# A change to a kernel

A Trainium2 kernel in raw Bass. Each change is traced through the code before it is run; then its result is given, and at the end why.

## The inputs

From the reference program:

~~~python
D_MODEL = 2048
BATCH = 1
SEQ = 256
DEPTH = 1
DEC_BATCH = 8
DEC_SEQ = 1
PAST_LEN = 2048
PAGE_SIZE = 128
N_MEM = 256
CHUNK = 128
GMLP_GROUPS = 6
GMLP_GROUP_DIM = 128
GMLP_WIDTH = GMLP_GROUPS * GMLP_GROUP_DIM
POOL_WINDOWS = (2, 4, 8, 16)
POOL_GROUPS = len(POOL_WINDOWS)
POOL_GROUP_DIM = 192
POOL_WIDTH = POOL_GROUPS * POOL_GROUP_DIM
POOL_STATE = max(POOL_WINDOWS) - 1
XA_HEADS = 4
XA_HEAD_DIM = 128
XA_WIDTH = XA_HEADS * XA_HEAD_DIM
N_BRANCHES = 3
IN_WIDTH = 2 * GMLP_WIDTH + POOL_WIDTH + XA_WIDTH + N_BRANCHES * D_MODEL
SPLITS = (GMLP_WIDTH, 2 * GMLP_WIDTH, 2 * GMLP_WIDTH + POOL_WIDTH,
          2 * GMLP_WIDTH + POOL_WIDTH + XA_WIDTH)
N_EXPERT_GROUPS = 4
EXPERTS_PER_GROUP = 8
N_EXPERTS = N_EXPERT_GROUPS * EXPERTS_PER_GROUP
TOP_K = 2
D_EXPERT = 512
EPS = 1e-6
kernel_name = "hybrid_gmlp_pool_memxattn_hmoe_step"
_drawn_inputs = setup_inputs
def setup_inputs(seed: int = 0) -> dict:
    key = jax.random.key(seed)
    ks = iter(jax.random.split(key, 48))
    f32 = jnp.float32
    def nrm(shape, scale):
        return jax.random.normal(next(ks), shape, f32) * scale
    def gain(shape):
        return 1.0 + 0.05 * jax.random.normal(next(ks), shape, f32)
    G, E = N_EXPERT_GROUPS, EXPERTS_PER_GROUP
    return {
        "x_prompt": nrm((BATCH, SEQ, D_MODEL), 1.0),
        "x_sample": nrm((DEC_BATCH, DEC_SEQ, D_MODEL), 1.0),
        "mem_prompt": nrm((BATCH, N_MEM, D_MODEL), 1.0),
        "cache_mem_k": nrm((DEPTH, DEC_BATCH, N_MEM, XA_HEADS, XA_HEAD_DIM), 1.0),
        "cache_mem_v": nrm((DEPTH, DEC_BATCH, N_MEM, XA_HEADS, XA_HEAD_DIM), 1.0),
        "state_pool": nrm((DEPTH, DEC_BATCH, POOL_STATE, POOL_WIDTH), 1.0),
        "g_mix": gain((DEPTH, D_MODEL)),
        "w_in": nrm((DEPTH, D_MODEL, IN_WIDTH), D_MODEL ** -0.5),
        "ln_v_g": gain((DEPTH, GMLP_WIDTH)),
        "ln_v_b": nrm((DEPTH, GMLP_WIDTH), 0.02),
        "w_s": nrm((DEPTH, GMLP_GROUPS, CHUNK, CHUNK), CHUNK ** -0.5),
        "b_s": gain((DEPTH, GMLP_GROUPS, CHUNK)),
        "w_pool": nrm((DEPTH, POOL_GROUPS, POOL_GROUP_DIM, POOL_GROUP_DIM), POOL_GROUP_DIM ** -0.5),
        "pool_scale": gain((DEPTH, POOL_WIDTH)),
        "g_mem": gain((DEPTH, D_MODEL)),
        "w_mkv": nrm((DEPTH, D_MODEL, 2 * XA_WIDTH), D_MODEL ** -0.5),
        "w_br_a": nrm((DEPTH, GMLP_WIDTH, D_MODEL), GMLP_WIDTH ** -0.5),
        "w_br_b": nrm((DEPTH, POOL_WIDTH, D_MODEL), POOL_WIDTH ** -0.5),
        "w_br_c": nrm((DEPTH, XA_WIDTH, D_MODEL), XA_WIDTH ** -0.5),
        "w_o": nrm((DEPTH, D_MODEL, D_MODEL), D_MODEL ** -0.5),
        "g_ffn": gain((DEPTH, D_MODEL)),
        "w_rg": nrm((DEPTH, D_MODEL, G), D_MODEL ** -0.5),
        "b_rg": nrm((DEPTH, G), 0.01),
        "w_re": nrm((DEPTH, G, D_MODEL, E), D_MODEL ** -0.5),
        "b_re": nrm((DEPTH, G, E), 0.01),
        "w_gate": nrm((DEPTH, G, E, D_MODEL, D_EXPERT), D_MODEL ** -0.5),
        "w_up": nrm((DEPTH, G, E, D_MODEL, D_EXPERT), D_MODEL ** -0.5),
        "w_down": nrm((DEPTH, G, E, D_EXPERT, D_MODEL), D_EXPERT ** -0.5),
        "g_final": gain((D_MODEL,)),
    }
def setup_inputs(seed=0):
    import zlib
    import numpy as np
    out = dict(_drawn_inputs(seed))
    spreads = {}
    factors = {'ln_v_b': 2.935, 'b_re': 8.39}
    for name, (base, spread) in spreads.items():
        noise = np.random.default_rng([zlib.crc32(name.encode()), seed]).standard_normal(out[name].shape)
        drawn = base * np.exp(spread * noise) if base else spread * noise
        out[name] = __import__('jax').numpy.asarray(drawn.astype(out[name].dtype))
    for name, factor in factors.items():
        out[name] = (out[name] * factor).astype(out[name].dtype)
    return out
~~~

## The kernel

This version passes the check below. Parts that the changes do not touch are left out, as marked.

~~~python
import concourse.bass as bass
from concourse import mybir
from contextlib import ExitStack
F32 = mybir.dt.float32
F32R = mybir.dt.float32r
BF16 = mybir.dt.bfloat16
I32 = mybir.dt.int32
ALU = mybir.AluOpType
ACT = mybir.ActivationFunctionType
AX = mybir.AxisListType
P = 128
D = 2048
KT = D // P
TP, TS = 256, 8
T = TP + TS
# ... lines 16 to 19 left out
BW = GG * P
# ... lines 21 to 24 left out
NG, NE = 4, 8
NX = NG * NE
# ... lines 27 to 31 left out
EPR = 4
ROUNDS = NX // EPR
CHUNK = 4096
CC = CHUNK // KT
FAR = 16384
N_MKV, N_Z, N_GRP = 8, 22, 8
N_OUT = N_Z + 8 * N_GRP
N_UNIT = N_MKV + N_OUT + KT
PIECES = 2
# ... lines 41 to 43 left out
Z_O = Z_G + 6 * N_GRP
Z_END = Z_O + 16
EARLY = (2, 3, 1, 9, 4)
CPR = 24
CREDIT = 8
PAIRS = CPR // 2
PAIR_SLOT = [4, 3, 0, 1, 2] * 2 + [0, 1]
HIGH_FIRST = (True, False, False, False, True)
# ... lines 52 to 57 stand in the diff
LAST_PAIR = 7
JOINT, QUARTER = 4, 4
WARM = 11
FIRST_PARTS = tuple((q, n, n + 1024) for q in range(3) for n in (0, 1024)) + ((3, 0, 2048),)
K_JOINT = KT - JOINT
_n = 0
def _span(count):
    global _n
    _n += count
    return _n - count
# ... lines 68 to 95 left out
SLOT = 3 * P
LG = 36
TURNS = 12
TURNED_AHEAD = 9
# ... lines 100 to 102 left out
def branch_kernel(nc, io, outs):
# ... lines 104 to 107 left out
    with ctx:
        def sb(name, n, dt=F32):
            return ctx.enter_context(nc.sbuf_tensor(name, [P, n], dt))
        def sem(name):
            return ctx.enter_context(nc.semaphore(name))
# ... lines 113 to 117 left out
        ident = sb("ident", P)
        small = sb("small", 304)
        npass_i = sb("npass_i", 1, I32)
        bank = [ctx.enter_context(nc.psum_tensor(f"bank{i}", [P, 512], F32)) for i in range(8)]
# ... lines 122 to 132 left out
        first = view(ring, 0, QUARTER, KT * P)
# ... lines 134 to 143 left out
        at = 0
        xs_rows, squares = view(side, 0, D), view(side, D, D)
        hcol = view(x_all, 0, KT, SLOT)
# ... lines 147 to 151 left out
        lgT = view(side, 4 * SLOT, SLOT)
        fold = view(side, 5 * SLOT, LG)
        at = 4096
# ... lines 155 to 211 left out
        pair = [view(ring, 0, 2 * CHUNK), view(ring, UNIT0, 2 * CHUNK), view(trunk, 0, 2 * CHUNK),
                view(side, 4096, 2 * CHUNK), view(side, 12544, 2 * CHUNK)]
        def place(c):
            s = PAIR_SLOT[c // 2]
            return s, ((c % 2 == 1) != HIGH_FIRST[s]) * CHUNK
        stage = view(trunk, 2 * CHUNK, CHUNK)
        def words(c, n0, n1, first):
            if first and c == STAGED:
                return stage[:, n0:n1]
            s, at = place(FIRST_PLACE[c] if first else c)
# ... lines 222 to 227 stand in the diff
                at -= CHUNK // 4
            return pair[s][:, at + n0:at + n1]
        def weights(c, jj, e, first):
            return words(c, jj * (CHUNK // 2) + e * DE, jj * (CHUNK // 2) + (e + 1) * DE, first)
# ... lines 232 to 235 left out
        at = 2048
# ... lines 237 to 243 left out
        ones = nc.alloc_sbuf_tensor_at("ones", [P, P], BF16, offset=arena + 4 * (SIDE0 + at + P // 2))
        sel4 = nc.alloc_sbuf_tensor_at("sel4", [P, P], BF16, offset=arena + 4 * (SIDE0 + at + P))
        tri, ones, sel4 = tri[:, :], ones[:, :], sel4[:, :]
# ... lines 247 to 249 left out
        lg = view(side, at, 3, 36)
# ... lines 251 to 258 left out
        spare = view(side, 3072, CHUNK // 4)
        at = 2 * CHUNK
# ... lines 261 to 266 left out
        npf = view(ring, at, 2)
        at += 2
        assert at <= UNIT0, at
        at = 12288
# ... lines 271 to 278 left out
        at = 12544 + 2 * CHUNK
        wr = view(side, at, KT, 36)
        lgb = view(side, at + 576, 36)
# ... lines 282 to 290 left out
        xgT = view(side, 0, KT, P)
# ... lines 292 to 298 left out
        gains, gmixc, gmemc, gffnr = view(small, 0, 60), view(small, 0, KT), view(small, 16, KT), view(small, 32, KT)
# ... lines 300 to 302 left out
        one_d, slot_rms = view(small, 230, 1), view(small, 234, 1)
        ssm, ssx, ssh = view(small, 60, 2), view(small, 62, 3), view(small, 65, 3)
        eps_col, ssf, ss_most = view(small, 244, 1), view(small, 245, 3), view(small, 248, 3)
        ssh4 = view(small, 259, 3, 4)
        rm, rx, rh = view(small, 68, 2), view(small, 70, 3), view(small, 73, 3)
# ... lines 308 to 315 left out
        full = [sem(f"pair{i}_full") for i in range(5)]
        second_in, last_in = [sem(f"second{q}_in") for q in range(PAIRS - 1)], sem("last_in")
        x_in, xt_in = [sem("x0_in"), sem("x1_in")], sem("xt_in")
        first_in = [sem(f"first{i}_in") for i in range(len(FIRST_PARTS))]
# ... lines 320 to 328 left out
        aux_ready, aux_done = sem("aux_ready"), sem("aux_done")
        br_ready, merged = sem("br_ready"), sem("merged")
# ... lines 331 to 338 left out
        sq_blk, sq_added, h_sqrt, sq_ready, wr_ok, sq_zero, ss_ready = (
            sem("sq_blk"), sem("sq_added"), sem("h_sqrt"), sem("sq_ready"), sem("wr_ok"), sem("sq_zero"), sem("ss_ready"))
        turned, rows_in, pos_ready = sem("turned"), sem("rows_in"), sem("pos_ready")
# ... lines 342 to 353 left out
        tri_ok, sel_ready, np_ready = sem("tri_ok"), sem("sel_ready"), sem("np_ready")
        e_used, p_ready, p_step, silu_done, h_ready, y_ready = (
            sem("e_used"), sem("p_ready"), sem("p_step"), sem("silu_done"), sem("h_ready"), sem("y_ready"))
# ... lines 357 to 362 stand in the diff
        y_final, ya_final, fin_ready, fin_sq = (
            sem("y_final"), sem("ya_final"), sem("fin_ready"), sem("fin_sq"))
        def raw_count(n, g=0):
# ... lines 366 to 368 left out
        def pair_fills(q):
            return sum(16 for k in range(q + 1) if PAIR_SLOT[k] == PAIR_SLOT[q])
        def round_fills(q):
            return sum(16 for k in range(PAIRS) if PAIR_SLOT[k] == PAIR_SLOT[q])
        units_v = dense_units.rearrange("m p n -> p m n")
        chunk_v = expert_chunks.rearrange("r c p n -> p c r n")
        pair_v = expert_chunks.rearrange("r (q t) p n -> r q (t p n)", t=2).rearrange("r q (p m) -> p q r m", p=P)
# ... lines 376 to 380 left out
        def _(sp):
# ... lines 382 to 385 left out
            for i, (q, n0, n1) in enumerate(FIRST_PARTS):
                sp.dma_start(first[:, q, n0:n1], first_rows[:, q, n0:n1]).then_inc(first_in[i], 16)
            for b in range(2):
                sp.sem_inc(raw_full[b], 16)
# ... lines 390 to 405 left out
            for n in range(6 - N_MKV, N_Z + 2):
# ... lines 407 to 447 left out
                if n == 15:
                    values_load(2)
                    values_load(3)
                    sp.wait_ge(aux_ready, A_SS + 1)
# ... lines 452 to 457 left out
            with sp.Fori(0, N_GRP - 1) as g:
                for u in range(2, 10):
                    sp.wait_ge(*lo_after(N_Z + u - 2, g))
                    if u == 6:
                        sp.sem_inc(sp_step, 1)
                    unit_load(sp, bass.ds(g * 8 + (N_MKV + N_Z + u - 2), 1), u % 2)
            def words_of(c, n0, n1, round_of, signal, first=False):
# ... lines 465 to 470 stand in the diff
                if c % 2 == 0 and pair_fills(c // 2) > 16:
                    sp.wait_ge(full[PAIR_SLOT[c // 2]], pair_fills(c // 2) - 16)
                if c < CPR - 1:
                    one_load(c, slice(0, 1), True)
                else:
                    words_of(c, 0, CHUNK // 2, slice(0, 1), last_in, True)
                    sp.sem_inc(quarter_full, 16)
                    words_of(c, CHUNK // 2, CHUNK, slice(0, 1), half_full, True)
            def pair_load(q, round_of, quarters=False):
                s = PAIR_SLOT[q]
                if q < PAIRS - 1:
                    sp.sem_inc(second_in[q], 16)
                    sp.dma_start(pair[s].rearrange("p (o n) -> p o n", o=1), pair_v[:, q, round_of, :]).then_inc(full[s], 16)
                else:
                    one_load(2 * q, round_of)
                    words_of(2 * q + 1, 0, CHUNK // 2, round_of, last_in)
                    if quarters:
                        words_of(2 * q + 1, CHUNK // 2, 3 * CHUNK // 4, round_of, half_full)
                        words_of(2 * q + 1, 3 * CHUNK // 4, CHUNK, round_of, quarter_full)
                    else:
                        sp.sem_inc(quarter_full, 16)
                        words_of(2 * q + 1, CHUNK // 2, CHUNK, round_of, half_full)
            for n in range(N_OUT - 6, N_OUT + 16):
                next_unit(N_MKV + n)
                if n == N_OUT - 6:
                    sp.wait_ge(aux_done, A_PL + 6)
                    sp.dma_start(wr, router_cols).then_inc(router_in, 16)
# ... lines 498 to 504 stand in the diff
                if n >= N_OUT:
# ... lines 506 to 511 stand in the diff
                words_of(c, half * (CHUNK // 2), (half + 1) * (CHUNK // 2), slice(0, 1), signal, True)
            sp.wait_ge(joint_used, 1)
# ... lines 514 to 517 left out
            sp.wait_ge(full[PAIR_SLOT[5]], pair_fills(5) - 16)
            half_load(10, 1, full[PAIR_SLOT[5]])
            sp.wait_ge(*lo_after(N_OUT + 15))
            half_load(5, 1, second_in[2])
# ... lines 522 to 525 left out
            half_load(STAGED, 1, full[PAIR_SLOT[STAGED // 2]])
            first_load(8)
            def pair_after(q, p, base, of_round, quarters=False):
                if p is not None:
                    sp.wait_ge(e_used, base + (p + 1))
                pair_load(q, of_round, quarters)
            def ones_after(q, p, base, of_round):
                for i in range(2):
                    if p is not None:
                        sp.wait_ge(e_used, base + (p + i))
                    one_load(2 * q + i, of_round)
            def first_after(c, p):
                sp.wait_ge(e_used, CREDIT + (p + 1))
# ... lines 539 to 547 stand in the diff
                first_after(c, c - 11 if c < 17 else c - 10)
            for c in (21, 22, 23):
                first_after(c, c - 6)
            for q, p in ((0, 12), (1, 14), (4, 20), (2, 22), (3, 23)):
                pair_after(q, p, CREDIT, slice(1, 2))
            sp.wait_ge(np_ready, 1)
            npass = sp.value_load(npass_i[0:1, 0:1], min_val=1, max_val=9)
            with sp.Fori(0, npass) as k:
                with sp.Fori(1, ROUNDS - 1) as r:
                    at = k * (ROUNDS * CPR) + r * CPR + CREDIT
# ... lines 558 to 561 left out
                last = k * (ROUNDS * CPR) + ((ROUNDS - 1) * CPR + CREDIT)
# ... lines 563 to 591 left out
        def _(pool):
            nc.gpsimd.memset(ident[:, :], 0.0).then_inc(pool_chain, 1)
# ... lines 594 to 609 left out
            pool.wait_ge(aux_ready, A_SO + 1)
            nc.gpsimd.memset(hcol[:, :, T:SLOT], 0.0).then_inc(x_zero, 1)
            pool.wait_ge(x_zero, 1)
            pool.wait_ge(gfin_in, 16)
            nc.gpsimd.tensor_copy(hcol[:, :, TP + G0], g_cols).then_inc(extra_cols, 1)
            pool.wait_ge(router_in, 48)
            nc.gpsimd.memset(side[:, 0:4 * SLOT], 0.0).then_inc(sq_zero, 1)
            nc.gpsimd.tensor_tensor(wr, wr, gffnr.unsqueeze(2).to_broadcast([P, KT, 36]), ALU.mult).then_inc(wr_ok, 1)
            pool.wait_ge(br_ready, 2 * N_GRP)
            pool.wait_ge(merged, 2 + 2 * N_GRP)
            nc.gpsimd.memset(lgT, 0.0).then_inc(lt_ok, 1)
            nc.gpsimd.tensor_tensor(fold, ident[:, 0:LG], ident[:, 64:64 + LG], ALU.add).then_inc(lt_ok, 1)
# ... lines 622 to 627 left out
            nc.gpsimd.memset(ones, 1.0).then_inc(pool_chain, 1)
# ... lines 629 to 650 left out
            for i, (k0, k1) in enumerate(((0, K_JOINT), (K_JOINT, KT))):
                pool.wait_ge(z_done, Z_O + k1)
                G.tensor_copy(hcol[:, k0:k1, TP + S0:TP + S0 + TS], hcol[:, k0:k1, TP:T]).then_inc(extra_cols, 1)
# ... lines 654 to 684 left out
        def _(act):
# ... lines 686 to 709 left out
            def first_high(b, q):
                js, signal = slice(4 * q, 4 * q + 4), (first_hi, 1) if q < 3 else (hi_done, PIECES)
# ... lines 712 to 759 left out
            def column_squares(k):
# ... lines 761 to 764 left out
                nc.scalar.activation(out, hcol[:, k, 0:T], ACT.Square).then_inc(sq_blk, 1)
# ... lines 766 to 781 left out
            def probs_columns(hd):
                act.wait_ge(ht_ready, hd + 1)
                if hd >= 2:
                    act.wait_ge(aux_ready, A_HO[hd - 2] + 1)
                nc.scalar.activation(PpT_flat[hd % 2], bank[7][:, :], ACT.Copy).then_inc(ht_done, 1)
# ... lines 787 to 789 left out
            def take_q(n):
                next_hi(n)
                nc.scalar.activation(qT[:, n - Z_Q, :], take_z(n)[:, 0:T], ACT.Copy).then_inc(z_done, 1)
            def take_p(n):
                next_hi(n)
                nc.scalar.activation(pT[:, n - Z_P, PAD:PAD + T], take_z(n)[:, 0:T], ACT.Copy).then_inc(z_done, 1)
# ... lines 796 to 807 left out
            nc.scalar.activation(rm, ssm, ACT.Sqrt, scale=1.0 / D, bias=eps_col).then_inc(mem_sqrt, 1)
# ... lines 809 to 825 left out
            nc.scalar.activation(lvar, lvar, ACT.Sqrt).then_inc(ln_sqrt, 1)
# ... lines 827 to 834 left out
            def gate_unit(g, u):
                used = (z_ready, g * 6 + (Z_G + u + 1)) if u < 6 else (br_ready, g * 2 + (u - 5))
                split_hi(u % 2, raw_count(N_Z + u + 2, g), used)
                if u < 2:
                    act.wait_ge(merged, g * 2 + (u + 1))
                if u < 6:
                    nc.scalar.activation(sg[:, u % 2, u // 2, :], bank[u % 2][:, 0:T], ACT.Sigmoid).then_inc(z_done, 1)
            def branch_high(i):
                j0, j1 = BR_PARTS[i]
                nc.scalar.activation(br_hi[:, j0:j1, :], brT[:, j0:j1, :], ACT.Copy).then_inc(br_hi_done, 1)
# ... lines 845 to 852 left out
            with act.Fori(1, N_GRP) as g:
                for u in range(8):
                    gate_unit(g, u)
            nc.scalar.activation(rm, rm, ACT.Sqrt)
            act.wait_ge(sq_zero, 1)
# ... lines 858 to 863 stand in the diff
                column_squares(k)
            act.wait_ge(lg_ready, KT // 2)
            act.wait_ge(lt_ok, 1)
            nc.scalar.activation(lgT[64:64 + LG, 0:T], bank[7][64:64 + LG, 0:T], ACT.Copy).then_inc(lgt_ready, 1)
            act.wait_ge(ss_ready, 1)
            nc.scalar.activation(rh, bank[4][:, 0:3], ACT.Sqrt, bias=eps_col).then_inc(h_sqrt, 1)
            def take_rows(i):
                act.wait_ge(turned, i + 1)
                nc.scalar.activation(x_all[:, i * 512:(i + 1) * 512], bank[i % 4][:, :], ACT.Copy).then_inc(rows_in, 1)
            for i in range(TURNED_AHEAD + 1):
                take_rows(i)
            act.wait_ge(lg_exp_in, 1)
# ... lines 876 to 881 stand in the diff
            act.wait_ge(e_used, CREDIT + STAGED + 1)
            for t in range(2):
                nc.scalar.activation(acc2[:, t, :].rearrange("p (j c) -> p j c", c=P), xr[:, t, :, :], ACT.Copy).then_inc(acc_ready, 1)
            act.wait_ge(np_ready, 1)
            npass = act.value_load(npass_i[0:1, 0:1], min_val=1, max_val=9)
            with act.Fori(0, npass) as k:
                with act.Fori(0, ROUNDS) as r:
                    it = k * ROUNDS + r
                    act.wait_ge(e_used, it * CPR + (CREDIT + 8))
                    nc.scalar.activation(hs, bank[0][:, :], ACT.Silu, scale=slot_rms).then_inc(silu_done, 1)
                    for n in range(4):
                        act.wait_ge(e_used, it * CPR + (CREDIT + 18 + 2 * n))
                        if n:
                            act.wait_ge(sq_done, it * 9 + (3 * n + 1))
                        nc.scalar.activation(y[:, n % 2, :], bank[2 + n][:, :], ACT.Copy).then_inc(y_ready, 1)
# ... lines 897 to 907 left out
            for t, (p0, p1, _, _) in enumerate(ACC):
# ... lines 909 to 912 left out
                nc.scalar.activation(rx[p0:p1, t:t + 1], ssf[p0:p1, t:t + 1], ACT.Sqrt,
                                     bias=ss_most[p0:p1, t:t + 1]).then_inc(f_sqrt, 1)
            act.wait_ge(f_rms, 2)
            nc.scalar.activation(acc2[:, 1, 1024:1536], acc2[:, 1, 1024:1536], ACT.Copy, scale=rx[:, 1:2]).then_inc(ya_final, 1)
            act.wait_ge(f_rms, 3)
            nc.scalar.activation(acc(2, 0, 1536), acc(2, 0, 1536), ACT.Copy, scale=rx[S0:S0 + TS, 2:3]).then_inc(ya_final, 1)
        @block.vector
        def _(dve):
# ... lines 921 to 925 left out
            def take(job):
                dve.wait_ge(aux_ready, job + 1)
# ... lines 928 to 932 left out
            V.memset(one_d, 1.0 / D).then_inc(pad_ok, 1)
            V.memset(eps_col, EPS).then_inc(ss_zero, 1)
            V.memset(small[:, 288:296], 1.0).then_inc(sq_done, 1)
            V.memset(rx, 1.0).then_inc(merged, 2)
            V.memset(rm, 1.0).then_inc(e_used, CREDIT)
# ... lines 938 to 948 left out
            def root_diag(root, i0, i1):
                link(V.reciprocal(r_all[:, i0:i1], r_all[:, i0:i1]))
                dve.wait_ge(id_ok, 1)
                for i in range(i0, i1):
                    V.tensor_scalar(diag[:, i, :], ident[:, :], r_all[:, i:i + 1], None, ALU.mult).then_inc(dg0_ready, 1)
# ... lines 954 to 967 left out
            def first_low(b, q):
                dve.wait_ge(*((first_hi, 2 * q + b + 1) if q < 3 else (hi_done, PIECES * (b + 1))))
                js, signal = slice(4 * q, 4 * q + 4), (first_lo, 1) if q < 3 else (lo_done, PIECES)
                V.tensor_tensor(w_lo[b][:, js, :], first_raw[b][q], w_hi[b][:, js, :], ALU.subtract).then_inc(*signal)
# ... lines 972 to 1164 left out
            def merge(g, b):
# ... lines 1166 to 1168 left out
                dve.wait_ge(br_ready, g * 2 + (b + 1))
                dve.wait_ge(merged, g * 2 + 2 + b)
# ... lines 1171 to 1180 left out
                V.tensor_tensor(mg_f[:, lo_cols], gp[:, 0, :], mg_f[:, hi_cols], ALU.subtract).then_inc(merged, 1)
# ... lines 1182 to 1194 left out
            def add_residual(k):
                ps = bank[k % 2] if k < K_JOINT + 2 else bank[2 + k % 2]
                dve.wait_ge(z_ready, Z_O + k + 1)
                V.tensor_tensor(hcol[:, k, 0:T], hcol[:, k, 0:T], ps[:, 0:T], ALU.add).then_inc(z_done, 1)
# ... lines 1199 to 1218 left out
            V.tensor_tensor(sq_last[:, 0:T], hcol[:, KT - 1, 0:T], hcol[:, KT - 1, 0:T], ALU.mult).then_inc(sq_ready, 1)
            dve.wait_ge(lg_ready, KT // 2)
            dve.wait_ge(lt_ok, 1)
            V.tensor_copy(lgT[0:LG, 0:T], bank[7][0:LG, 0:T]).then_inc(lgt_ready, 1)
            dve.wait_ge(router_in, 48)
            dve.wait_ge(tri_ok, 6)
            dve.wait_ge(h_sqrt, 1)
            link(V.reciprocal(rh, rh))
            dve.wait_ge(lgs_ready, 1)
            for t in range(3):
                ins = V.scalar_tensor_tensor(out=lg[:, t, :], in0=bank[5][:, t * LG:(t + 1) * LG], scalar=rh[:, t:t + 1], in1=lgb,
                                             op0=ALU.mult, op1=ALU.add)
            link(ins)
            def over(a, n):
                return a.unsqueeze(2).to_broadcast([P, 3, n])
            def ranks(vals, n, out):
                d, ahead = (v.rearrange("p t i j -> p t (i j)")[:, :, 0:n * n].rearrange("p t (i j) -> p t i j", j=n) for v in (beats, duel))
# ... lines 1236 to 1238 left out
                link(V.tensor_reduce(out, ahead, AX.X, ALU.add))
            gl = lg[:, :, 0:NG]
# ... lines 1241 to 1244 left out
            link(V.tensor_tensor(t32, lg[:, :, NG:36].rearrange("p t (g e) -> p t g e", g=NG),
# ... lines 1246 to 1262 left out
                                cidx.unsqueeze(1).to_broadcast([P, EPR, CAP]), ALU.is_equal).then_inc(p_step, 1)
            dve.wait_ge(first_turned, 1)
            V.tensor_scalar(xgT[:, 0, :], bank[7][:, 0:P], gffnr[:, 0:1], None, ALU.mult).then_inc(first_taken, 1)
            link(V.tensor_copy(pos[:, :, 0:NX], ps_pos))
            dve.wait_ge(tot_ready, 1)
            V.tensor_reduce(npf[:, 0:1], bank[4][:, 0:NX], AX.X, ALU.max).then_inc(aux_done, 1)
            dve.wait_ge(aux_done, A_E + 1)
            link(V.tensor_scalar(thr2, thr, npf[:, 0:1], None, ALU.is_lt))
            link(V.tensor_reduce(npf[:, 1:2], thr2, AX.X, ALU.add))
            V.tensor_copy(npass_i[:, :], npf[:, 1:2]).then_inc(np_ready, 1)
            dve.wait_ge(aux_ready, A_E + 1)
            V.tensor_scalar(xgT[:, 1, :], bank[5][:, 0:P], gffnr[:, 1:2], None, ALU.mult).then_inc(first_taken, 1)
            def slot_hot(places, count):
                V.tensor_tensor(P01, places.unsqueeze(3).to_broadcast([P, 3, EPR, CAP]),
                                cidx.unsqueeze(1).unsqueeze(1).to_broadcast([P, 3, EPR, CAP]), ALU.is_equal).then_inc(p_step, 1)
                dve.wait_ge(p_step, count)
            def slot_weights(e0):
                V.tensor_tensor(Pw, P01, combx[:, :, e0].unsqueeze(3).to_broadcast([P, 3, EPR, CAP]), ALU.mult).then_inc(p_ready, 1)
            def take_gather(q, base, job):
                dve.wait_ge(aux_ready, base + (A_E + job + 1))
                V.tensor_tensor(xgT[:, 2 * q:2 * q + 2, :], bank[7 - job % 2][:, 0:2 * P].rearrange("p (j t) -> p j t", j=2),
                                gffnr[:, 2 * q:2 * q + 2].unsqueeze(2).to_broadcast([P, 2, P]), ALU.mult).then_inc(aux_done, 1)
            link(V.tensor_scalar(pos[:, :, NX:NX + EPR], pos[:, :, 0:EPR], -float(CAP), None, ALU.add))
            dve.wait_ge(np_ready, 1)
            npass = dve.value_load(npass_i[0:1, 0:1], min_val=1, max_val=9)
            with dve.Fori(0, npass) as k:
                with dve.Fori(0, ROUNDS) as r:
                    it = k * ROUNDS + r
                    def add(n, job):
                        for t, (p0, p1, _, _) in enumerate(ACC):
                            dve.wait_ge(aux_ready, it * JPR + (A_E + job + t + 1))
                            xv = acc(t, n * 512, (n + 1) * 512)
                            V.tensor_tensor(xv, xv, like(t, bank[7 - (job + t) % 2][p0:p1, :]), ALU.add).then_inc(aux_done, 1)
                    for q in range(1, 8):
# ... lines 1297 to 1302 left out
                        dve.wait_ge(aux_ready, it * JPR + (A_E + q + 1))
# ... lines 1304 to 1308 left out
                    for t, (p0, p1, _, _) in enumerate(ACC):
                        dve.wait_ge(aux_ready, it * JPR + (A_E + JOB_LATE + t + 1))
                        V.tensor_copy(acc(t, 3 * 512, D), like(t, bank[2 + t][p0:p1, :])).then_inc(aux_done, 1)
                    dve.wait_ge(e_used, it * CPR + (CREDIT + SPARED + 1))
                    dve.wait_ge(aux_ready, it * JPR + (A_E + JOB_PW + 1))
# ... lines 1314 to 1322 left out
                    dve.wait_ge(e_used, it * CPR + (CREDIT + 16))
                    V.scalar_tensor_tensor(out=h.rearrange("s j p -> s (j p)"), in0=bank[1][:, :], scalar=slot_rms, in1=hs,
                                           op0=ALU.mult, op1=ALU.mult).then_inc(h_ready, 1)
                    dve.wait_ge(aux_ready, it * JPR + (A_E + JOB_H + 1))
# ... lines 1327 to 1363 left out
        def _(pe):
# ... lines 1365 to 1479 left out
            for t, (t0, cnt) in enumerate(TILES):
                for i in range(2):
# ... lines 1482 to 1484 left out
                    ins.then_inc(aux_ready, 1)
# ... lines 1486 to 1494 left out
            sample_scores(ss, 6, TS).then_inc(aux_ready, 1)
# ... lines 1496 to 1504 left out
            ins.then_inc(aux_ready, 1)
# ... lines 1506 to 1514 left out
            sample_values(so, 6, TS).then_inc(aux_ready, 1)
# ... lines 1516 to 1521 left out
            tr(ps[:, 0:P], so_sb, ident[:, :]).then_inc(aux_ready, 1)
# ... lines 1523 to 1526 left out
            for t in range(2):
                for i in range(2):
# ... lines 1529 to 1532 left out
                    ins.then_inc(aux_ready, 1)
# ... lines 1534 to 1536 left out
            ins.then_inc(aux_ready, 1)
            for n in range(18, N_Z):
                blk(n)
            def pooled():
# ... lines 1541 to 1543 left out
                for k in (0, 3):
# ... lines 1545 to 1549 left out
                    mm(low[:, 0:T], block[0, 1][0:half], d[1][0:half], start=False, stop=True).then_inc(aux_ready, 1)
# ... lines 1551 to 1553 left out
                    mm(mid[half:P, 0:T], block[1, 2][:, half:P], d[2], start=False, stop=True).then_inc(aux_ready, 2)
# ... lines 1555 to 1557 left out
            def branches(g):
                pe.wait_ge(br_split, 3)
                for b in range(2):
                    pe.wait_ge(merged, g * 2 + (b + 1))
# ... lines 1562 to 1564 left out
                    ins.then_inc(br_ready, 1)
# ... lines 1566 to 1570 left out
            with pe.Fori(1, N_GRP) as g:
# ... lines 1572 to 1574 left out
            pe.wait_ge(merged, 2 * N_GRP)
            def logits(m):
                for i in range(2):
                    k = 2 * m + i
                    pe.wait_ge(z_done, Z_O + k + 1)
                    ins = mm(bank[7][64 * i:64 * i + LG, 0:T], wr[:, k, :], hcol[:, k, 0:T], start=m == 0, stop=m == KT // 2 - 1)
                ins.then_inc(lg_ready, 1)
            def beside(k):
                def rows(j):
# ... lines 1584 to 1589 stand in the diff
            pe.wait_ge(x_zero, 1)
            for k in range(K_JOINT):
                three_products(z(Z_O + k), k % 2, mg_hi, mg_lo, 0, KT, lo_after(N_OUT + k),
                               beside(k)).then_inc(z_ready, 1)
            for u in range(JOINT):
                b, lo = u % 2, lo_after(N_OUT + K_JOINT + u)
                for i in range(JOINT):
# ... lines 1597 to 1602 left out
                    for jj in range(QUARTER):
# ... lines 1604 to 1616 left out
            def turn(i):
                if i in (0, 9):
                    pe.wait_ge(extra_cols, 2 + i // 9)
                if i >= 4:
                    pe.wait_ge(rows_in, i - 3)
                for b in range(4):
                    k, t = divmod(4 * i + b, 3)
                    ins = tr(bank[i % 4][:, b * P:(b + 1) * P], hcol[:, k, t * P:(t + 1) * P], ident[:, :])
                ins.then_inc(turned, 1)
            def square_sums(part, last=False):
                for t in range(3):
                    ins = mm(bank[4][:, t:t + 1], part[:, t * P:(t + 1) * P], one_d, start=False, stop=last and t == 2)
                return ins
            pe.wait_ge(sq_added, KT - 2)
            square_sums(sq_sum)
            logits(KT // 2 - 1)
            pe.wait_ge(sq_ready, 1)
            square_sums(sq_last, True).then_inc(ss_ready, 1)
            pe.wait_ge(lgt_ready, 2)
            pe.wait_ge(lt_ok, 2)
            for t in range(3):
                ins = mm(bank[5][:, t * LG:(t + 1) * LG], lgT[0:64 + LG, t * P:(t + 1) * P], fold[0:64 + LG, :], start=True, stop=True)
            ins.then_inc(lgs_ready, 1)
            for i in range(TURNED_AHEAD):
                turn(i)
            pe.wait_ge(sel_ready, 2)
            pe.wait_ge(tri_ok, 6)
            ps = bank[6]
            mm(ps[:, 0:3 * NX], tri, sel4[:, 0:3 * NX], start=True, stop=False)
            for u in range(2):
                ins = mm(ps[:, (u + 1) * NX:3 * NX].rearrange("p (t x) -> p t x", x=NX), ones,
                         self_[:, u, :].unsqueeze(1).to_broadcast([P, 2 - u, NX]), start=False, stop=u == 1)
            ins.then_inc(pos_ready, 1)
            for u in range(3):
                ins = mm(bank[4][:, 0:NX], ones, self_[:, u, :], start=u == 0, stop=u == 2)
            ins.then_inc(tot_ready, 1)
            turn(TURNED_AHEAD)
            pe.wait_ge(rows_in, 2)
            def gather(q, base, job):
                pe.wait_ge(aux_done, base + (A_E + job - 1))
                ps = bank[7 - job % 2]
                for jj in range(2):
                    for t in range(3):
                        n = (P, P, KS)[t]
                        ins = mm(ps[:, jj * P:(jj + 1) * P], xr[0:n, t, 2 * q + jj, :], P01f[0:n, t, :],
                                 start=t == 0, stop=t == 2)
                ins.then_inc(aux_ready, 1)
# ... lines 1664 to 1667 left out
                return ins
            def gather_roots(b):
                for t in range(3):
                    n = TILES[t][1]
                    ins = mm(bank[b][:, 2 * P:2 * P + 1], P01f[0:n, t, :], rh[0:n, t:t + 1], start=t == 0, stop=t == 2)
                return ins
            for jj, (b, signal) in enumerate(((7, first_turned), (5, aux_ready))):
                for t in range(3):
                    pe.wait_ge(p_step, t + 1)
                    n = (P, P, KS)[t]
                    ins = mm(bank[b][:, 0:P], xr[0:n, t, jj, :], P01f[0:n, t, :], start=t == 0, stop=t == 2)
                ins.then_inc(signal, 1)
            pe.wait_ge(half0_full, 48)
            pe.wait_ge(rows_in, 9)
            pe.wait_ge(first_taken, 1)
            def blocks(v):
                return v.rearrange("p (j c) -> p j c", c=P)
            def expert_round(it, first):
# ... lines 1686 to 1688 left out
                def scatter_late():
                    pe.wait_ge(y_ready, it * 4 + 1)
                    if first:
                        for t, (_, _, _, cnt) in enumerate(ACC):
                            mm(blocks(bank[2 + t][0:cnt, :]), ident[:, 0:cnt], xr[:, t, 12:16, :], start=True, stop=True).then_inc(aux_ready, 1)
                        return
                    for t, (_, _, t0, cnt) in enumerate(ACC):
                        mm(bank[2 + t][0:cnt, :], PwT[:, t0:t0 + cnt], y[:, 1, :], start=False,
                           stop=True).then_inc(aux_ready, 1)
# ... lines 1698 to 1705 left out
                def scatter(n):
                    for t, (_, _, t0, cnt) in enumerate(ACC):
# ... lines 1708 to 1710 left out
                        mm(ps[0:cnt, :], PwT[:, t0:t0 + cnt], y[:, n % 2, :], start=True, stop=True).then_inc(aux_ready, 1)
                for c in range(CPR):
                    if first and c in (3, 4):
                        turn(TURNED_AHEAD + c - 2)
                    if first and 1 <= c < 8:
                        pe.wait_ge(rows_in, (6 * c + 5) // 4 + 1)
                    if 1 <= c < 8:
                        pe.wait_ge(aux_done, it * JPR + (A_E + c))
                        gather_row(2 * c, 7).then_inc(even_turned, 1)
                        ins = gather_row(2 * c + 1, 6)
# ... lines 1721 to 1726 stand in the diff
                        pe.wait_ge(late_half, 32 * HALVED)
                    if c == 8:
                        ps = eaux(JOB_PW)
                        pe.wait_ge(p_ready, it + 1)
                        for t, (t0, cnt) in enumerate(TILES):
                            ins = tr(ps[:, t0:t0 + cnt], Pwf[0:cnt, t, :], ident[0:cnt, 0:cnt])
                        ins.then_inc(aux_ready, 1)
# ... lines 1734 to 1757 left out
                    if c == 16:
# ... lines 1759 to 1762 left out
                        ins.then_inc(aux_ready, 1)
                        pe.wait_ge(aux_done, it * JPR + (A_E + JOB_H + 1))
                    if c % 2 == 0:
                        pe.wait_ge(full[PAIR_SLOT[c // 2]], it * round_fills(c // 2) + pair_fills(c // 2))
                    elif c < CPR - 1:
                        pe.wait_ge(second_in[c // 2], it * 16 + 16)
                    elif c == CPR - 1:
                        pe.wait_ge(last_in, it * 16 + 16)
                    for jj in range(2):
                        if jj and c == 0 and first:
                            pe.wait_ge(first_taken, 2)
                        elif jj and c < 8:
                            pe.wait_ge(aux_done, it * JPR + (A_E + c + 1))
                        if jj and c == CPR - 1:
                            last_columns(2)
                            for half, arrived in enumerate((half_full, quarter_full)):
                                pe.wait_ge(arrived, it * 16 + 16)
                                part = words(c, (2 + half) * (CHUNK // 4), (3 + half) * (CHUNK // 4), first)
                                part = part.rearrange("p (e n) -> p e n", e=EPR)
# ... lines 1782 to 1797 left out
                    ins.then_inc(e_used, 1)
# ... lines 1799 to 1824 left out
        both = out[:, 2 * q:2 * q + 2][:, order].transpose(0, 2, 1, 3)
# ... lines 1826 to 1831 left out
def pack_units(w_mkv, w_in, w_br_a, w_br_b, w_br_c, w_o):
# ... lines 1833 to 1852 left out
    last = wo[:, K_JOINT * P:].reshape(JOINT, QUARTER, P, JOINT, P)
# ... lines 1854 to 1868 left out
def pool_blocks(w_pool):
    import numpy as np
    full = np.zeros((BW, BW), np.float32)
# ... lines 1872 to 1884 left out
    both = np.concatenate([np.asarray(w_rg)[0], np.asarray(w_re)[0].transpose(1, 0, 2).reshape(D, NX)], axis=1)
# ... lines 1886 to 1891 left out
    arrays, ins, outs = {}, [], []
# ... lines 1893 to 1916 left out
~~~

## The check

Each version is built for the chip and then run in the instruction-level simulator with its race detector on. The run must end, and the outputs must be finite and agree with the reference within bounds. A version can fail by a data race, a semaphore race, a deadlock, NaN or inf, wrong values, a read of memory that it has not written, or a refusal by the build. The simulator fills memory that was never written with NaN and refuses most reads of bytes that still belong to an earlier tile.

## Change 1, to the kernel above

~~~diff
--- before.py
+++ after.py
@@ -52,6 +52,7 @@
 SINGLES = 10
 STAGED = 6
 SPARED, SHIFTED = 11, (11, 12, 13)
+PARKED = ((5, 128, 384), (6, 272, 240), (7, 264, 248), (4, 360, 152))
 FIRST_PLACE = {c: c for c in range(6)} | {c: c - 1 for c in range(7, 11)} | {c: c - 11 for c in range(11, 21)} | {21: 4, 22: 5, 23: 6}
 FREED_BY = {5: 1, 6: 3, 7: 5, 8: 7, 9: 9, 10: 15, 11: 17}
 AHEAD = {0: None, 1: None, 2: 21, 3: 23, 4: None}
@@ -222,6 +223,10 @@
             if first and c in SHIFTED:
                 if n1 <= CHUNK // 4 and c == SPARED:
                     return spare[:, n0:n1]
+                if n1 <= CHUNK // 2 and c == SPARED:
+                    return pair[s][:, at + CHUNK // 4 + n0:at + CHUNK // 4 + n1]
+                if c == SPARED:
+                    at -= CHUNK // 4
                 if n1 <= CHUNK // 4:
                     s, at = place(FIRST_PLACE[c - 1])
                     at += CHUNK
@@ -357,6 +362,7 @@
         sq_done, f_var, f_sqrt, f_rms = sem("sq_done"), sem("f_var"), sem("f_sqrt"), sem("f_rms")
         cidx_step, half_full, quarter_full, spread_ok = sem("cidx_step"), sem("half_full"), sem("quarter_full"), sem("spread_ok")
         tot_ready, half_used, late_half = sem("tot_ready"), sem("half_used"), sem("late_half")
+        park_in, parked, unparked = sem("park_in"), sem("parked"), sem("unparked")
         g_ready, g_taken, half0_full = sem("g_ready"), sem("g_taken"), sem("half0_full")
         first_turned, first_taken = sem("first_turned"), sem("first_taken")
         even_turned, even_taken = sem("even_turned"), sem("even_taken")
@@ -465,6 +471,9 @@
                 at = place(c)[1]
                 src = chunk_v[:, c, round_of, n0:n1] if c // 2 == PAIRS - 1 else pair_v[:, c // 2, round_of, at + n0:at + n1]
                 sp.dma_start(words(c, n0, n1, first).rearrange("p (o n) -> p o n", o=1), src).then_inc(signal, 16)
+            def chunk_half(c, n0, n1):
+                at = place(c)[1]
+                return pair_v[:, c // 2, 0:1, at + n0:at + n1]
             def one_load(c, round_of, first=False):
                 words_of(c, 0, CHUNK, round_of, second_in[c // 2] if c % 2 else full[PAIR_SLOT[c // 2]], first)
             def first_load(c):
@@ -498,7 +507,8 @@
                     sp.dma_start(lgb[:, 0:NG], row(b_rg[0], P)).then_inc(router_in, 16)
                     sp.dma_start(lgb[:, NG:36], row(b_re[0].rearrange("g e -> (g e)"), P)).then_inc(router_in, 16)
                     first_load(0)
-                    words_of(SPARED, 0, CHUNK // 4, slice(0, 1), late_half, True)
+                    sp.dma_start(spare.rearrange("p (o n) -> p o n", o=1),
+                                 chunk_half(SPARED, CHUNK // 4, CHUNK // 2)).then_inc(park_in, 16)
                 if N_OUT - 6 < n < N_OUT - 1:
                     js = slice((n - N_OUT + 5) * 4, (n - N_OUT + 6) * 4)
                     sp.dma_start(hcol[:, js, 0:T], x_cols[:, js, :]).then_inc(xcol_in, 16)
@@ -506,6 +516,9 @@
                     k = n - N_OUT
                     if k == 3:
                         sp.wait_ge(merged, 2 + 2 * N_GRP)
+                    if k == 4:
+                        sp.wait_ge(parked, len(PARKED))
+                        words_of(SPARED, 0, CHUNK // 4, slice(0, 1), late_half, True)
                     if 3 <= k < 3 + 2 * len(EARLY) and k % 2:
                         first_load(EARLY[k // 2 - 1])
             def half_load(c, half, signal):
@@ -539,9 +552,15 @@
                 first_load(c)
             for c in SHIFTED:
                 sp.wait_ge(half_used, c - 10)
-                words_of(c, CHUNK // 4, 3 * CHUNK // 4, slice(0, 1), late_half, True)
+                if c == SPARED:
+                    words_of(c, CHUNK // 2, CHUNK, slice(0, 1), late_half, True)
+                else:
+                    words_of(c, CHUNK // 4, 3 * CHUNK // 4, slice(0, 1), late_half, True)
                 sp.wait_ge(e_used, CREDIT + (c - 10))
-                words_of(c, 3 * CHUNK // 4, CHUNK, slice(0, 1), second_in[c // 2] if c % 2 else full[PAIR_SLOT[c // 2]], True)
+                if c == SPARED:
+                    sp.sem_inc(second_in[c // 2], 16)
+                else:
+                    words_of(c, 3 * CHUNK // 4, CHUNK, slice(0, 1), second_in[c // 2] if c % 2 else full[PAIR_SLOT[c // 2]], True)
                 if c + 1 in SHIFTED:
                     words_of(c + 1, 0, CHUNK // 4, slice(0, 1), late_half, True)
             for c in range(11 + HALVED, 21):
@@ -858,6 +877,13 @@
             for k in range(K_JOINT):
                 split_hi(k % 2, raw_count(N_OUT + k + 2), (z_ready, Z_O + k + 1))
                 column_squares(k)
+                if k == 0:
+                    act.wait_ge(park_in, 16)
+                    act.wait_ge(br_ready, 2 * N_GRP)
+                    at = 0
+                    for b, n, count in PARKED:
+                        nc.scalar.activation(bank[b][:, n:n + count], spare[:, at:at + count], ACT.Copy).then_inc(parked, 1)
+                        at += count
             for u in range(JOINT - 2):
                 split_hi(u % 2, raw_count(N_OUT + K_JOINT + u + 2), (joint_used, u + 1))
             for k in range(K_JOINT, KT - 1):
@@ -876,6 +902,12 @@
             nc.scalar.activation(r4[0], r4[0], ACT.Exp).then_inc(lg_exp, 1)
             act.wait_ge(lg_exp_in, 2)
             nc.scalar.activation(r1[5], r1[5], ACT.Exp).then_inc(lg_exp, 1)
+            act.wait_ge(e_used, CREDIT + 1)
+            act.wait_ge(parked, len(PARKED))
+            at = CHUNK // 4
+            for b, n, count in PARKED:
+                nc.scalar.activation(words(SPARED, at, at + count, True), bank[b][:, n:n + count], ACT.Copy).then_inc(unparked, 1)
+                at += count
             for i in range(TURNED_AHEAD + 1, TURNS):
                 take_rows(i)
             act.wait_ge(rows_in, TURNS)
@@ -1584,6 +1616,7 @@
                     if k == 0 and j >= KT - 2:
                         pe.wait_ge(merged, 2 * N_GRP + j + 3 - KT)
                     if k == 1 and j == 8:
+                        pe.wait_ge(parked, len(PARKED))
                         mm(bank[4][:, 0:3], ident[:, :], hcol[:, 0, T:T + 3], start=True, stop=False)
                 return rows
             pe.wait_ge(wr_ok, 1)
@@ -1721,6 +1754,8 @@
                         if c == 7:
                             ins = gather_roots(6)
                         ins.then_inc(aux_ready, 1)
+                    if first and c == 7:
+                        pe.wait_ge(unparked, len(PARKED))
                     if c == 7:
                         scatter_late()
                     if first and c == 11:
~~~

### Trace

1. The diff, hunk by hunk.
 - `PARKED`: four pieces, bank 5 from 128 (384), bank 6 from 272 (240), bank 7 from 264 (248), bank 4 from 360 (152).
 - `words`: a new layout for chunk 11 in the first round.
 - Semaphores `park_in`, `parked`, `unparked`.
 - `chunk_half`: a DRAM slice.
 - SP: loads quarter 1 of chunk 11 into `spare`; at k == 4 waits `parked` and loads quarter 0 there.
 - SP, SHIFTED loop: chunk 11 gets one 2048-word load, and a `sem_inc` replaces its last quarter's load.
 - ACT after column 0: four copies `spare` to PSUM.
 - ACT after the exps: four copies PSUM to `pair`.
 - PE: wait `parked` before the bank 4 seed; wait `unparked` at c == 7.

2. Sizes. 384+240+248+152 = 1024 = `CHUNK // 4`, and each piece ends at column 512. `spare` is `view(side, 3072, 1024)`, ending at 4096, where `pair[3]` starts. All pieces are inside one bank and `spare`.

3. Does the new layout of chunk 11 hold? `FIRST_PLACE[11]` = 0, and `place(0)` gives slot 4 with at = 4096. Quarter 0 is in `spare`. Quarter 1 (n1 <= 2048) goes to at+2048..at+3072. The rest takes 1024 off twice, so words 2048..4096 land at at+0..at+2048. Chunk 12's first quarter goes through `place(FIRST_PLACE[11])` to at+3072..at+4096. The four parts are disjoint. `weights` cuts 512-word blocks, so no block straddles a boundary. ACT's unpark slices have n1 = 1408, 1648, 1896 and 2048, all in the middle branch.

4. Source of the parked data: `place(11)[1]` is 0, since slot 4 is `HIGH_FIRST` and 11 is odd. `pair_v[:, 5, 0:1, 1024:2048]` is quarter 1, by the same offset that `words_of` uses. Both sides are [128, 1, 1024]. Values agree.

5. Counts on `late_half`. Chunk 11 gives 16 (quarter 0) + 16 (second half); chunks 12 and 13 give 32 each: 96. PE waits `32 * HALVED` at c == 11; the three SHIFTED chunks make that 96. `second_in[5]` still gets 16, now from `sp.sem_inc`. That increment no longer promises data, but the `late_half` wait covers the DMA parts and `unparked` covers quarter 1. Closed.

6. Is `spare` overwritten before ACT has read it? SP waits `parked` 4, and each of the four copies adds one on completion. Then quarter 0 is loaded. Closed by `sp.wait_ge(parked, len(PARKED))`.

7. Can parking hit banks still read by `merge`? ACT waits `br_ready`, which only says PE finished the branches. However, `split_hi` at k = 0 carries `(z_ready, Z_O + 1)`. That increment follows PE's j = 15 wait for `merged` 2*N_GRP + 15 + 3 - 16 = 2*N_GRP + 2. `merged` starts at 2 and sixteen merges make 18, so every merge is done. The body of `split_hi` is left out, but its argument is that wait. Closed.

8. PE writes after parking. Output columns at this point use banks 0 and 1, as `add_residual` shows; the joint columns use 0 to 3. The bank 4 seed and every printed logits call on bank 7 come after k == 1, j == 8, which waits `parked`. `start=True` clears bits, not data (the Trainium skill's PSUM page). Parking is therefore ordered.

9. Is parked data overwritten before it is fetched? `lgs` uses bank 5 columns 0:108, positions bank 6 0:96, totals bank 4 0:32, the first gathers 0:128 in banks 7 and 5, the roots column 256 of bank 6. `turn` uses banks 0 to 3. `gather_row`'s body is left out; the printed gathers stay under column 257. `scatter_late` writes whole rows of bank 4, after PE's `unparked` wait. No byte overlap is visible.

10. Deadlock? SP's wait at k == 4 needs ACT past column 0, whose raw units SP has already issued. ACT's second wait is `e_used` CREDIT + 1, i.e. PE's chunk 0, which needs rows 0 to 8 (`rows_in` 9); ACT took rows 0 to 9 before. Rows 10 and 11 follow unparking; PE needs `rows_in` 11 only at c = 6 ((41)//4 + 1) and issues those turns at c = 3 and 4. No cycle.

11. Destination of the unpark: chunk 0's third quarter, read by PE up to `e_used` CREDIT + 1, which ACT waits for. PE reads it at c = 11 after `unparked`. SP's loads go to other quarters. Closed. ACT fp32 access to SBUF and PSUM is legal at 4-byte offsets.

12. Which other engines touch banks 5, 6, 7 and 4 while ACT fetches the pieces? ACT starts once chunk 0 is finished:
 `act.wait_ge(e_used, CREDIT + 1)`
 and reads bank 5, then 6, 7, 4, all 128 partitions. PE after chunk 0 goes straight to c = 1: it waits `rows_in` (11//4 + 1 = 3, long met) and `aux_done` A_E + 1, then issues `gather_row(2, 7)` and `gather_row(3, 6)`. These write banks 7 and 6. The wait for `unparked` comes only at c == 7.

13. Does anything else order the two? `rows_in` needs are 3, 5, 6, 8, 9 for c = 1 to 5, and ACT has already supplied 10. So c = 1 to 5 do not depend on the unpark. c = 6 is the first that does, through `rows_in` 11. Conversely ACT waits for nothing from c = 1. DVE likewise reads banks 7 and 6 for `xgT`, after its waits for `even_turned` and `aux_ready`, unordered with ACT.

14. Do disjoint columns save it? The Trainium skill's PSUM page says that two engines on one bank and quadrant at once collide, that the footprint's columns do not matter, and that guarding must be by bank × quadrant. ACT's 240 columns of bank 6 and 248 of bank 7 cover all four quadrants, as do PE's 128-partition gathers. By the ScalarE page a copy runs at about 0.83 ns per element plus about 186 ns, so bank 5 takes roughly 500 ns, and banks 6 and 7 are read over the next 800 ns, just when c = 1 gathers into 7 and 6. Overlap is likely.

15. Does the printed older code allow the same? ACT and DVE both read bank 7 for `lgT`, but at rows 64:100 and 0:36, which are different quadrants. The gathers alternate banks 7 and 6 with `even_turned` between. So the older accesses that are printed keep to the bank rule, and the unpark is the exception.

16. Weighing. Layout, counts, values, slots and waits for progress all close; parking itself is ordered. The remaining fault is ACT's reads of banks 6 and 7 against PE's gathers and DVE's reads at c = 1 to 5, in the same quadrants, with nothing ordering them. Column ranges are disjoint, so a detector going by bytes alone would let it pass, which leaves a real chance. The forecast is a PSUM bank conflict, met at the first unpark in round 0.

Verdict before the run: it fails with a data race (chance of passing: 42 in 100).

### Result

The version failed with a data race.

~~~text
PsumBankConflict: PSUM bank conflict (core 0): Activation READ(bank6) and the earlier PE WRITE(bank6) both use PSUM bank 6, partitions 0-31, and nothing orders them: the earlier instruction is PE instruction #5473 and engine Activation is only synchronized with PE instructions through #5467.
Prior Instruction I-6200 :  PE Matmult out=[dt.float32@bank6_set:[[512, 128], [1, 128]]] in=[dt.float32@trunk_set+12544:[[12672, 65], [1, 128]], dt.float32@x_all_set+1408:[[6144, 65], [1, 128]]] start_tensor_calc=False stop_tensor_calc=True tile_size=(128, 128) tile_position=(0, 0)  update:S[aux_ready]++1
Current Instruction I-1348 : ACT Activation out=[dt.float32@side_set+19072:[[21520, 128], [1, 240]]] in=[dt.float32@bank6_set+272:[[512, 128], [1, 240]], 0, 1, 0] func=ActivationFunctionType.Copy  update:S[unparked]++1
~~~

## Trying a fix

Step 12 already found it: ACT's unpark read of bank 6 from column 272 meets the c = 1 `gather_row(3, 6)` of PE, #5473. The gathers' six matmuls follow #5467, the last one ACT's `e_used` wait covers. Bank 7 is exposed likewise. PE must wait for `unparked` before both gathers, which orders DVE's reads too.

~~~diff
--- before.py
+++ after.py
@@ -1746,4 +1746,6 @@
                     if first and c in (3, 4):
                         turn(TURNED_AHEAD + c - 2)
+                    if first and c == 1:
+                        pe.wait_ge(unparked, len(PARKED))
                     if first and 1 <= c < 8:
                         pe.wait_ge(rows_in, (6 * c + 5) // 4 + 1)
@@ -1755,6 +1757,4 @@
                             ins = gather_roots(6)
                         ins.then_inc(aux_ready, 1)
-                    if first and c == 7:
-                        pe.wait_ge(unparked, len(PARKED))
                     if c == 7:
                         scatter_late()
~~~

ACT's four copies start after `e_used` CREDIT + 1 and need nothing from c = 1, so PE's earlier wait cannot close a cycle. Gathers into banks 7 and 6, DVE's reads of them, `scatter_late` and chunk 11 then all follow the unpark. DVE's earlier bank reads precede `first_taken` 2, met inside chunk 0. The remaining risk is a fault the message hid, in a left-out line or in the new chunk 11 layout; the printed counts close, so passing is likely. Chance of passing: 84 in 100.

The patched version passed the check.

The run confirms that PE's `unparked` wait, moved to c == 1, ends the conflict without a deadlock; the patched version was not run on a chip. It cures the fault and gives up the unpark's overlap with chunks 1 to 5; c = 6 already had to wait, because ACT supplies `rows_in` 11 only after its four copies. By the printed lines, waiting for 3 copies at c = 1 and 4 at c == 7 would leave bank 4's copy free; that was not run. "The gathers' six matmuls" is likely but a guess: `gather_row`'s body is left out.

## Why change 1 failed

The deciding rule is in the Trainium skill's PSUM page: accesses of two engines are kept apart by bank and 32-partition quadrant, whatever their columns. Before the change ACT had no printed access to banks 6 and 7 between chunks 0 and 7; `take_rows` reads banks 0 to 3. On a chip an overlap raises `PSUM_COLLISION` and colliding reads mostly return wrong data, by the PSUM page; the timing there is not run.

The trace in hindsight. Steps 12 to 14 decided it, and they hold: they named the gather, the `e_used` wait and the late `unparked` wait. The sums hold too: pieces 1024; `rows_in` 3, 5, 6, 8, 9 and 11; copy times near 506, 386 and 393 ns.

The doubt in step 16, whether a detector "going by bytes alone would let it pass", is settled: it goes by bank and quadrant. No conflict was reported at parking or at bank 5's unpark, which came earlier on ACT.

Step 5 (`HALVED` = 3), step 7 (the body of `split_hi`), step 8 (banks of the output products), step 9 (the body of `gather_row`) and the DVE reads in step 13 rest on left-out lines. The patched version passed with the layout, the counts and the parking unchanged, which agrees with steps 3 to 9.

To carry over. When data is parked in spare columns of a PSUM bank, check that every other engine's access to that bank and quadrant is ordered with both the parking and the fetching copy, whatever the columns; a wait placed only before the first overwrite of those bytes is too late if another engine touches that bank and quadrant earlier.
